# Last expert's tail: the final down-projection weights loaded in two halves, and the closing RMS norm merged into one pass and reordered across SP, ACT and DVE

A Trainium2 kernel in raw Bass, reviewed for correctness before it was run.

## The reference

~~~python
import jax, jax.numpy as jnp
from jax import lax
import numpy as np
D_MODEL = 1024
BATCH = 1
SEQ = 128
DEPTH = 1
DEC_BATCH = 1
DEC_SEQ = 512
PAST_LEN = 128
GRID_W = 64
D_CONV = D_MODEL // 2
CONV_GROUPS = 8
CONV_WIDTH = 3
GLA_HEADS = 4
GLA_DV = (D_MODEL - D_CONV) // GLA_HEADS
GLA_DK = GLA_DV // 2
GLA_DK_TOT = GLA_HEADS * GLA_DK
GLA_DV_TOT = GLA_HEADS * GLA_DV
GLA_LOW_RANK = 16
GLA_TAU = 16.0
GLA_CHUNK = 64
N_EXPERTS = 16
EC_CAPACITY_FACTOR = 2
D_EXPERT = 1024
N_MOD = 6
EPS = 1e-6
SPLIT_SIZES = (D_CONV, D_CONV, D_CONV, GLA_DK_TOT, GLA_DK_TOT, GLA_DV_TOT, GLA_DV_TOT, 2 * GLA_LOW_RANK)
P_TOT = 3 * D_CONV + 2 * GLA_DK_TOT + 2 * GLA_DV_TOT + 2 * GLA_LOW_RANK
kernel_name = "hybrid_conv_gla_ec_moe_diffusion_step"
def _rmsnorm(x, g):
    xf = x.astype(jnp.float32)
    r = lax.rsqrt(jnp.mean(xf * xf, axis=-1, keepdims=True) + EPS)
    return (xf * r).astype(x.dtype) * g
def _centred_conv3(u, w, bias):
    pad = [(0, 0)] * (u.ndim - 2) + [(1, 1), (0, 0)]
    up = jnp.pad(u, pad)
    L = u.shape[-2]
    return up[..., :L, :] * w[0] + up[..., 1:L + 1, :] * w[1] + up[..., 2:, :] * w[2] + bias
def _gla_chunked(q, k, v, log_a, s0):
    Bn, H, T, DK = q.shape
    DV = v.shape[-1]
    C = GLA_CHUNK
    N = T // C
    f32 = jnp.float32
    q = q.astype(f32).reshape(Bn, H, N, C, DK) * (DK ** -0.5)
    k = k.astype(f32).reshape(Bn, H, N, C, DK)
    v = v.astype(f32).reshape(Bn, H, N, C, DV)
    b = jnp.cumsum(log_a.astype(f32).reshape(Bn, H, N, C, DK), axis=3)
    b_last = b[:, :, :, -1:, :]
    q_d = q * jnp.exp(b)
    k_d = k * jnp.exp(-b)
    k_s = k * jnp.exp(b_last - b)
    mask = jnp.tril(jnp.ones((C, C), dtype=bool))
    att = jnp.where(mask, jnp.einsum('bhncd,bhnsd->bhncs', q_d, k_d), 0.0)
    o_intra = jnp.einsum('bhncs,bhnsv->bhncv', att, v)
    kv = jnp.einsum('bhncd,bhncv->bhndv', k_s, v)
    decay = jnp.exp(b_last[:, :, :, 0, :])
    def step(s, inp):
        q_n, dec_n, kv_n = inp
        o = jnp.einsum('bhcd,bhdv->bhcv', q_n, s)
        s = dec_n[..., None] * s + kv_n
        return s, o
    s_fin, o_inter = lax.scan(step, s0.astype(f32),
                              (jnp.moveaxis(q_d, 2, 0), jnp.moveaxis(decay, 2, 0), jnp.moveaxis(kv, 2, 0)))
    o = o_intra + jnp.moveaxis(o_inter, 0, 2)
    return o.reshape(Bn, H, T, DV), s_fin
def _gla_bidir(q, k, v, la_f, la_b, s_f, s_b):
    o_f, sf = _gla_chunked(q, k, v, la_f, s_f)
    fl = lambda t: jnp.flip(t, axis=2)
    o_b, sb = _gla_chunked(fl(q), fl(k), fl(v), fl(la_b), s_b)
    return o_f + fl(o_b), sf, sb
def _mixer(h, s_f, s_b, grid, w_in, w_conv, b_conv, w_a_up_f, b_a_f, w_a_up_b, b_a_b, g_gla_norm, w_out):
    Bn, T, _ = h.shape
    p = h @ w_in
    offs = []
    acc = 0
    for s in SPLIT_SIZES[:-1]:
        acc += s
        offs.append(acc)
    xb, xc, xv, q, k, v, og, a_low = jnp.split(p, offs, axis=-1)
    u = xc * xv
    if grid:
        rows = T // GRID_W
        y_a = _centred_conv3(u.reshape(Bn, rows, GRID_W, D_CONV), w_conv, b_conv).reshape(Bn, T, D_CONV)
    else:
        y_a = _centred_conv3(u, w_conv, b_conv)
    y_a = xb * y_a
    heads = lambda t, d: jnp.transpose(t.reshape(Bn, T, GLA_HEADS, d), (0, 2, 1, 3))
    la_f = jax.nn.log_sigmoid((a_low[..., :GLA_LOW_RANK] @ w_a_up_f + b_a_f).astype(jnp.float32)) / GLA_TAU
    la_b = jax.nn.log_sigmoid((a_low[..., GLA_LOW_RANK:] @ w_a_up_b + b_a_b).astype(jnp.float32)) / GLA_TAU
    o, sf, sb = _gla_bidir(heads(q, GLA_DK), heads(k, GLA_DK), heads(v, GLA_DV),
                           heads(la_f, GLA_DK), heads(la_b, GLA_DK), s_f, s_b)
    o = o * lax.rsqrt(jnp.mean(o * o, axis=-1, keepdims=True) + EPS) * g_gla_norm[None, :, None, :].astype(jnp.float32)
    o = jnp.transpose(o, (0, 2, 1, 3)).reshape(Bn, T, GLA_DV_TOT).astype(h.dtype)
    y_b = o * jax.nn.silu(og)
    return jnp.concatenate([y_a, y_b], axis=-1) @ w_out, sf, sb
def _ec_moe(h, w_router, w_gate, w_up, w_down):
    Bn, T, _ = h.shape
    cap = EC_CAPACITY_FACTOR * T // N_EXPERTS
    probs = jax.nn.softmax((h @ w_router).astype(jnp.float32), axis=-1)
    gates, idx = lax.top_k(jnp.swapaxes(probs, 1, 2), cap)
    bidx = jnp.arange(Bn)[:, None, None]
    xs = h[bidx, idx]
    a = jax.nn.silu(jnp.einsum('becd,edf->becf', xs, w_gate)) * jnp.einsum('becd,edf->becf', xs, w_up)
    y = jnp.einsum('becf,efd->becd', a, w_down) * gates[..., None].astype(h.dtype)
    return jnp.zeros_like(h).at[bidx, idx].add(y)
def _layer(x, mod, s_f, s_b, grid, g_norm1, g_norm2, w_in, w_conv, b_conv, w_a_up_f, b_a_f,
           w_a_up_b, b_a_b, g_gla_norm, w_out, w_router, w_gate, w_up, w_down):
    shift1, scale1, gate1, shift2, scale2, gate2 = jnp.split(mod, N_MOD, axis=-1)
    h = _rmsnorm(x, g_norm1) * (1.0 + scale1) + shift1
    m, sf, sb = _mixer(h, s_f, s_b, grid, w_in, w_conv, b_conv, w_a_up_f, b_a_f, w_a_up_b, b_a_b, g_gla_norm, w_out)
    x = x + gate1 * m
    h = _rmsnorm(x, g_norm2) * (1.0 + scale2) + shift2
    x = x + gate2 * _ec_moe(h, w_router, w_gate, w_up, w_down)
    return x, sf, sb
def setup_inputs(seed: int = 0) -> dict:
    key = jax.random.key(seed)
    ks = jax.random.split(key, 24)
    nrm = lambda k, shape, s: jax.random.normal(k, shape, jnp.float32) * s
    D = D_MODEL
    return {
        "x_prompt": nrm(ks[0], (BATCH, SEQ, D), 1.0),
        "x_sample": nrm(ks[1], (DEC_BATCH, DEC_SEQ, D), 1.0),
        "state_gla_fwd": nrm(ks[2], (DEC_BATCH, DEPTH, GLA_HEADS, GLA_DK, GLA_DV), 0.5),
        "state_gla_bwd": nrm(ks[3], (DEC_BATCH, DEPTH, GLA_HEADS, GLA_DK, GLA_DV), 0.5),
        "c": nrm(ks[4], (DEC_BATCH, D), 1.0),
        "c_ctx": nrm(ks[5], (D,), 1.0),
        "w_mod": nrm(ks[6], (DEPTH, D, N_MOD * D), 0.5 * D ** -0.5),
        "b_mod": nrm(ks[7], (DEPTH, N_MOD * D), 0.02),
        "g_norm1": 1.0 + nrm(ks[8], (DEPTH, D), 0.02),
        "g_norm2": 1.0 + nrm(ks[9], (DEPTH, D), 0.02),
        "w_in": nrm(ks[10], (DEPTH, D, P_TOT), D ** -0.5),
        "w_conv": nrm(ks[11], (DEPTH, CONV_WIDTH, D_CONV), CONV_WIDTH ** -0.5),
        "b_conv": nrm(ks[12], (DEPTH, D_CONV), 0.02),
        "w_a_up_f": nrm(ks[13], (DEPTH, GLA_LOW_RANK, GLA_DK_TOT), GLA_LOW_RANK ** -0.5),
        "b_a_f": 1.0 + nrm(ks[14], (DEPTH, GLA_DK_TOT), 0.5),
        "w_a_up_b": nrm(ks[15], (DEPTH, GLA_LOW_RANK, GLA_DK_TOT), GLA_LOW_RANK ** -0.5),
        "b_a_b": 1.0 + nrm(ks[16], (DEPTH, GLA_DK_TOT), 0.5),
        "g_gla_norm": 1.0 + nrm(ks[17], (DEPTH, GLA_HEADS, GLA_DV), 0.02),
        "w_out": nrm(ks[18], (DEPTH, D, D), D ** -0.5),
        "w_router": nrm(ks[19], (DEPTH, D, N_EXPERTS), D ** -0.5),
        "w_gate": nrm(ks[20], (DEPTH, N_EXPERTS, D, D_EXPERT), D ** -0.5),
        "w_up": nrm(ks[21], (DEPTH, N_EXPERTS, D, D_EXPERT), D ** -0.5),
        "w_down": nrm(ks[22], (DEPTH, N_EXPERTS, D_EXPERT, D), D_EXPERT ** -0.5),
        "g_final": 1.0 + nrm(ks[23], (D,), 0.02),
    }
def reference(x_prompt, x_sample, state_gla_fwd, state_gla_bwd, c, c_ctx, w_mod, b_mod, g_norm1, g_norm2,
              w_in, w_conv, b_conv, w_a_up_f, b_a_f, w_a_up_b, b_a_b, g_gla_norm, w_out, w_router,
              w_gate, w_up, w_down, g_final):
    n_ctx = x_prompt.shape[0]
    zero_state = jnp.zeros((n_ctx, GLA_HEADS, GLA_DK, GLA_DV), jnp.float32)
    xp = x_prompt
    xs = x_sample
    new_f, new_b = [], []
    for l in range(DEPTH):
        lw = (g_norm1[l], g_norm2[l], w_in[l], w_conv[l], b_conv[l], w_a_up_f[l], b_a_f[l],
              w_a_up_b[l], b_a_b[l], g_gla_norm[l], w_out[l], w_router[l], w_gate[l], w_up[l], w_down[l])
        mod_ctx = (jax.nn.silu(c_ctx) @ w_mod[l] + b_mod[l])[None, None, :]
        xp, sf, sb = _layer(xp, mod_ctx, zero_state, zero_state, False, *lw)
        new_f.append(sf)
        new_b.append(sb)
        mod_lat = (jax.nn.silu(c) @ w_mod[l] + b_mod[l])[:, None, :]
        xs, _, _ = _layer(xs, mod_lat, state_gla_fwd[:, l], state_gla_bwd[:, l], True, *lw)
    y_prompt = _rmsnorm(xp, g_final)
    y_sample = _rmsnorm(xs, g_final)
    new_state_gla_fwd = jnp.stack(new_f, axis=1)
    new_state_gla_bwd = jnp.stack(new_b, axis=1)
    return (y_prompt, y_sample, new_state_gla_fwd, new_state_gla_bwd)
_drawn_inputs = setup_inputs
def setup_inputs(seed=0):
    import zlib
    import numpy as np
    out = dict(_drawn_inputs(seed))
    spreads = {}
    factors = {'state_gla_fwd': 8.0,
     'state_gla_bwd': 8.0,
     'g_norm2': 7.779,
     'b_conv': 8.0,
     'g_gla_norm': 8.0,
     'g_final': 2.898}
    for name, (base, spread) in spreads.items():
        noise = np.random.default_rng([zlib.crc32(name.encode()), seed]).standard_normal(out[name].shape)
        drawn = base * np.exp(spread * noise) if base else spread * noise
        out[name] = __import__('jax').numpy.asarray(drawn.astype(out[name].dtype))
    for name, factor in factors.items():
        out[name] = (out[name] * factor).astype(out[name].dtype)
    return out
~~~

## The kernel before

This version passed the check below.

Parts that the change does not touch are left out, as marked.

~~~python
from contextlib import ExitStack
import concourse.bass as bass
from concourse import mybir
F32 = mybir.dt.float32
F32R = mybir.dt.float32r
U32 = mybir.dt.uint32
I32 = mybir.dt.int32
ALU = mybir.AluOpType
ACT = mybir.ActivationFunctionType
AX = mybir.AxisListType
P = 128
D = 1024
KC = D // P
T_LAT, T_CTX = 512, 128
T = T_LAT + T_CTX
NT = T // P
HALF = T // 2
GRID_W = 64
CH = D // 2 // P
H, DK, DV = 4, 64, 128
C = 64
NCH, NCH_LAT = T // C, T_LAT // C
LR = 16
TAU = 16.0
E = 16
CAP_L, CAP_C = 2 * T_LAT // E, 2 * T_CTX // E
SLOTS = CAP_L + CAP_C
NMOD = 6
EPS = 1e-6
P_TOT = 3 * 512 + 2 * H * DK + 2 * H * DV + 2 * LR
R_BMOD, R_G1, R_G2, R_C, R_CONV, R_BCONV, R_GLA, R_BA = 0, 48, 56, 64, 80, 92, 96, 100
R_ALL = 104
WORK = 16512
RING_SLOTS = 8
TURNS = RING_SLOTS + 2
RING_PLACES = (1, 2, 3, 7, 5, 0, 6, 4, 8, 9)
BY_ROWS = RING_PLACES.index(8)
SLOT = 4 * D * 4
RING = 229368 // 32 * 32 - RING_SLOTS * SLOT
A_X = WORK
A_G2B = A_X + 20480
A_GFIN = A_G2B + 8192
A_CONST = A_GFIN + 4096
A_P2 = A_CONST + 3776
assert A_CONST == A_X + 2 * SLOT
R_HT = RING
R_HLO = R_HT + 20480
R_U = R_HLO + 20480
R_QD = R_U + 10240
R_KD = R_QD + 10240
R_KST = R_KD + 10240
R_V = RING + 7 * SLOT
R_FIN = R_V + 10240
R_ALOW = R_FIN + 2048
P1_SLOTS = (5, 6, 0, 3, 7)
W_YT = A_P2
W_KS = W_YT + 10240
W_HI = W_YT + 20480
W_XR = W_HI + 16384
B_XS = A_P2
B_XT = B_XS + 8192
B_G = B_XT + 6144
B_GC = B_G + 2048
B_AT = B_GC + 2048
B_ATC = B_AT + 2048
B_YL = B_ATC + 1024
B_YC = B_YL + 4096
B_XGL = B_YC + 2048
B_XGC = B_XGL + 2048
B_G2L = B_XGC + 1024
B_G2C = B_G2L + 2048
B_GFL = B_G2C + 1024
B_GFC = B_GFL + 2048
B_ADD = B_GFC + 1024
B_GFIN = B_ADD + 1024
assert B_GFIN + 4096 <= RING and W_XR + 8192 <= RING
PAD = 32
def first_phase_jobs():
# ... lines 79 to 89 left out
KV_PAIRS = [(0, 7), (1, 6), (2, 5), (3, 4), (8, 9)]
JOBS = first_phase_jobs()
OPENED = ["q0", "q1", "k0"]
LATE = ["wo0", "oT4", "wo1", "x2T0", "wo2", "x2T1", "lg0", "lg1", "wo3", "x2T2", "lg2", "wo4", "x2T3", "lg3", "pT", "g1_1"]
HELD = {"q0": "modT3b", "q1": "modT3b", "k0": "modT3b", "mod5": "la2", "wo4": "pT"}
FORCED = {"o0": 1, "att2": 0, "rbT": 3, "o1": 2, "xb2": 3, "att3": 0, "wo3": 1, "x2T2": 0, "lg2": 2, "wo4": 3, "x2T3": 0, "lg3": 1, "g2_0": 2, "g2_1": 1, "x2T4": 2, "g1_1": 0, "ixT": 0, "lg4": 3, "pTc": 1, "ixTc": 3, "pcT": 1}
PAIR, BEFORE = {}, {}
# ... lines 97 to 100 left out
CLAIMS = claims_in_order()
# ... lines 102 to 113 left out
LAST_ON = place_jobs()
assert sorted(CLAIMS + [f"lp{t}" for t in range(NT)]) == sorted(JOBS)
QUARTERS = ["0a", "2a", "0b", "2b", "1a", "3a", "1b", "3b"]
MOD_ORDER = QUARTERS + [4, 9, 5, 10, 6, 11, 7, 8]
UNITS = ["mod0", "mod2", "qk", "mod1", "mod3", "v", "mod4", "mod9", "mod5", "xc", "xv", "mod10", "mod6", "og", "mod11",
         "mod7", "xb", "mod8", "wo0", "wo1"]
PLACES = [2, 5, 0, 1, 4, 1, 6, 0, 6, 0, 1, 6, 6, 0, 6, 1, 1, 0, 0, 1]
IN_COLS = {"xb": 0, "xc": 512, "xv": 1024, "qk": 1536, "v": 2048, "og": 2560}
CHUNK_UNITS = ["qk", "v", "xc", "xv", "og", "xb"]
QK_PARTS = {f"qk{q}": slice(2 * q, 2 * q + 2) for q in range(4)}
SPLITS = [(part, j) for part in QK_PARTS for j in range(3)] + [("qk", 3)]
SPLITS += [(name, j) for name in CHUNK_UNITS[1:] + ["wo0", "wo1"] for j in range(4)]
CHUNK_JOBS = {"qk": ("q0", "q1", "k0", "k1"), "v": ("v4",) * 4,
# ... lines 127 to 143 left out
def build(nc, x_prompt, x_sample, s_fwd, s_bwd, c, c_ctx, w_mod, b_mod, g_norm1, g_norm2, w_in, w_conv, b_conv,
# ... lines 145 to 147 left out
    with ctx:
        def at(name, offset, shape, dt=F32):
            return nc.alloc_sbuf_tensor_at(name, shape, dt, offset=offset)
        def sem(name):
            return ctx.enter_context(nc.semaphore(name))
# ... lines 153 to 250 left out
        RTK = B_YL
# ... lines 252 to 264 left out
        hn = nc.dram_tensor("hn", [T, D], F32, kind="Internal").ap()
        sums = nc.dram_tensor("sums", [T + PAD, D], F32, kind="Internal").ap()
# ... lines 267 to 269 left out
        pairs = [ctx.enter_context(nc.psum_tensor(f"pair{i}", [P, 2 * 512], F32)) for i in range(4)]
# ... lines 271 to 346 left out
        def claim(pe, name):
            if BEFORE[name]:
                for signal, value in read_by[BEFORE[name]]:
                    pe.wait_ge(signal, value)
            return pairs[PAIR[name]]
        def claim_last(pe, pair):
            for signal, value in read_by[LAST_ON[pair]]:
                pe.wait_ge(signal, value)
        def result(eng, name):
            eng.wait_ge(job_done, job(name) + 1)
# ... lines 357 to 377 left out
        def _(sp):
            def load_unit(n):
# ... lines 380 to 388 left out
                else:
                    src = w_in[0, :, IN_COLS[name]:IN_COLS[name] + 512]
                sp.dma_start(p1w[place][:, :, :], src.rearrange("(k p) n -> p k n", p=P)).then_inc(p1_full[place], 16)
            def load_mod_quarter(u):
                first = P * mod_chunks(u).start
# ... lines 394 to 400 left out
            for t in range(NT):
                src = x_sample[0, tile(t), :] if t < NT - 1 else x_prompt[0]
                sp.dma_start(x_sb[:, t, :], src).then_inc(x_in[t], 16)
            for q in range(4):
                load_mod_quarter(QUARTERS[2 * q])
# ... lines 406 to 434 left out
            for t in range(NT):
                src = x_sample[0, tile(t), :] if t < NT - 1 else x_prompt[0]
                sp.dma_start(x_sb[:, t, :], src).then_inc(x_in[t], 16)
            def load_rows(n):
                e, u = divmod(n, 6)
                half = u // 2 if u < 4 else u - 4
                w = (w_gate, w_up)[u % 2] if u < 4 else w_down
                src = w[0, e, half * 512:(half + 1) * 512, :]
                sp.dma_start(ring[n % TURNS].rearrange("p k n -> p (k n)"), src.rearrange("(p k) n -> p (k n)", p=P)
                             ).then_inc(w_full[n % TURNS], 16)
            def load_part(n, j):
                src = (w_gate, w_up)[n % 2][0, n // 6, n % 6 // 2 * 512:n % 6 // 2 * 512 + 512, :]
                sp.wait_ge(sums_out[j], 32)
                sp.wait_ge(job_done, job(f"x2T{j}") + 1)
                sp.dma_start(ring[n][:, j, :], src.rearrange("(p k) n -> p k n", p=P)[:, j, :]).then_inc(w_full[n], 16)
            def load_later(n):
                before, v = divmod(n - TURNS, 6)
                if v < 4:
                    sp.wait_ge(gu_used, 2 * before + 1 + v // 2)
# ... lines 454 to 468 left out
            sp.wait_ge(ctx_scaled, 1)
            sp.dma_start(hn[tile(NT - 1), :], xr[:, 0, :]).then_inc(hn_out[0], 16)
            load_rows(6)
            sp.wait_ge(x2c_ready, 2)
            load_rows(7)
            load_part(BY_ROWS, 3)
            sp.wait_ge(job_done, job("lg4") + 1)
            sp.wait_ge(sums_ctx, 32)
            load_rows(9)
            for n in range(TURNS, 6 * (E - 1)):
                load_later(n)
            sp.dma_start(gfin[:, :], g_final.partition_broadcast(P)).then_inc(gfin_in, 16)
            for n in range(6 * (E - 1), 6 * E):
                load_later(n)
            for t in range(NT):
                if t == 0:
                    sp.wait_ge(d_used, 2 * (E - 1))
                    sp.wait_ge(y_added, 16 * (E - 1))
                sp.dma_start(x_sb[:, t, :], sum_l[tile(t), :] if t < NT - 1 else sum_c[0:P, :]).then_inc(sums_back[t], 16)
            for t, signal, value in ((2, fin_ready, 1), (0, fin_scaled, 1), (3, fin_ready, 2), (1, fin_scaled, 2)):
                sp.wait_ge(signal, value)
                sp.dma_start(y_sample[0, tile(t), :], x_sb[:, t, :]).then_inc(fin_out, 16)
            sp.wait_ge(fin_scaled, 3)
            sp.dma_start(y_prompt[0], x_sb[:, 4, :]).then_inc(fin_out_c, 16)
            sp.wait_ge(fin_out, 64)
            sp.wait_ge(fin_out_c, 16)
            sp.wait_ge(last_out, 32)
        @block.gpsimd
        def _(pool):
            g = nc.gpsimd
            steps = [0]
            def link(ins):
                steps[0] += 1
                ins.then_inc(pool_chain, 1)
                pool.wait_ge(pool_chain, steps[0])
            g.memset(silu_c[:, :, :], 0.0).then_inc(const_ready, 1)
            g.memset(eps_col[:, :], EPS)
            g.memset(eps2_col[:, :], 2.0 * EPS)
            g.memset(half_col[:, :], -0.5)
# ... lines 508 to 537 left out
            for half in range(2):
# ... lines 539 to 541 left out
                pool.wait_ge(x_in[NT - 1], 32)
                g.tensor_tensor(x_sb[:, NT - 1, cols], x_sb[:, NT - 1, cols], xr[:, 0, cols], ALU.add).then_inc(x2c_ready, 1)
            pool.wait_ge(idx_ready, 1)
            pool.wait_ge(hn_out[0], 32)
            pool.wait_ge(hn_out[1], 32)
            g.indirect_dma_start(xs[0:CAP_L, 0, :], None, hn[0:T_LAT, :],
                                 bass.IndirectOffsetOnAxis(ap=gather_idx[0:CAP_L, 0:1], axis=0)).then_inc(xs_full[0], 16)
            c = slice(NT - 1, NT)
            pool.wait_ge(ss_ready, 2 * NT)
            link(g.tensor_scalar(rms[:, 1, c], rms[:, 0, c], EPS, None, ALU.add))
            g.tensor_tensor(rms[:, 3, c], rms[:, 1, c], half_col[:, :], ALU.pow).then_inc(rootc_ready, 1)
            pool.wait_ge(rootc_ready, 1)
            def gather_first():
                pool.wait_ge(idx_ready, 2)
                pool.wait_ge(hn_out[0], 48)
                g.indirect_dma_start(xs[CAP_L:SLOTS, 0, :], None, hn[:, :],
                                     bass.IndirectOffsetOnAxis(ap=first_ctx[0:CAP_C, 0:1], axis=0)).then_inc(xs_ctx, 16)
            def gather(e):
# ... lines 560 to 562 left out
                if e >= 3:
                    pool.wait_ge(xs_turned, e - 2)
                g.indirect_dma_start(xs[:, e % 2, :], None, hn[:, :],
                                     bass.IndirectOffsetOnAxis(ap=gather_idx[:, e:e + 1], axis=0)
                                     ).then_inc(xs_full[e % 2], 16)
            def add_rows(e):
                pool.wait_ge(yl_ready, e + 1)
                pool.wait_ge(yc_ready, e + 1)
                if e:
                    pool.wait_ge(y_added, 16 * e)
                g.indirect_dma_start(sums, bass.IndirectOffsetOnAxis(ap=gather_idx[0:SLOTS, e:e + 1], axis=0), y_rows[:, :], None,
                                     compute_op=ALU.add).then_inc(y_added, 16)
            gather_first()
            gather(1)
            pool.wait_ge(idx_ready, 3)
            for t in range(NT - 1):
                pool.wait_ge(sums_out[t], 32)
            pool.wait_ge(sums_ctx, 32)
            for e in range(E - 1):
                if e + 2 < E:
                    gather(e + 2)
                add_rows(e)
            pool.wait_ge(y_added, 16 * (E - 1))
            g.indirect_dma_start(left_l[:, :], None, rows_l,
                                 bass.IndirectOffsetOnAxis(ap=row_l[:, E - 1:E], axis=0)).then_inc(left_in, 16)
            g.indirect_dma_start(left_c[:, :], None, rows_c,
                                 bass.IndirectOffsetOnAxis(ap=left_row_c[:, 0:1], axis=0)).then_inc(left_in, 16)
            pool.wait_ge(gfin_in, 16)
            for i, t in enumerate((0, 1, 3, 4)):
                pool.wait_ge(sums_back[t], 48 if t < NT - 1 else 32)
                g.tensor_tensor(final_gain[:, i, :], x_sb[:, t, :], gfin[:, :], ALU.mult).then_inc(fin_pool, 1)
            pool.wait_ge(fin_out, 64)
            pool.wait_ge(last_ready, 1)
            g.indirect_dma_start(y_sample[0].rearrange("t (b n) -> (t b) n", b=2),
                                 bass.IndirectOffsetOnAxis(ap=row_l[:, E - 1:E], axis=0), y_l[:, :], None
                                 ).then_inc(last_out, 16)
            pool.wait_ge(fin_out_c, 16)
            pool.wait_ge(last_ready, 2)
            g.indirect_dma_start(y_prompt[0].rearrange("t (b n) -> (t b) n", b=4),
                                 bass.IndirectOffsetOnAxis(ap=row_c[:, E - 1:E], axis=0), y_c[:, :], None,
                                 bounds_check=4 * T_CTX - 1, oob_is_err=False).then_inc(last_out, 16)
        @block.scalar
        def _(act):
            a = nc.scalar
            steps = [0]
            def link(ins):
                steps[0] += 1
                ins.then_inc(act_chain, 1)
                act.wait_ge(act_chain, steps[0])
            for r0, width, src in (
                (R_C, P, c[0].rearrange("(r p) -> r p", p=P)),
                (R_C + KC, P, c_ctx.rearrange("(r p) -> r p", p=P)),
# ... lines 615 to 621 left out
            ):
                act.dma_start(param_rows[r0:r0 + src.shape[0], 0:width], src).then_inc(prm_in, 16)
            act.dma_start(param_rows[R_BA:R_BA + H, DK:P], b_a_b[0].rearrange("(h d) -> h d", d=DK)).then_inc(prm_in, 16)
            act.wait_ge(const_ready, 2)
            a.activation(smax[:, 0, 0:1], one_col[:, 0:1], ACT.Sqrt)
            def mod_row(u):
                pp = result(act, f"mod{u}")
# ... lines 629 to 633 left out
            def square_sum(t):
                a.activation(xr[:, t % 2, :], x_sb[:, t, :], ACT.Square, scale=D ** -0.5, accum_out=rms[:, 0, t:t + 1]
                             ).then_inc(ss_ready, 1)
            for t in range(NT):
# ... lines 638 to 641 left out
            act.wait_ge(ss_ready, NT)
            a.activation(rms[:, 2, :], rms[:, 0, :], ACT.Sqrt, bias=eps_col[:, 0:1]).then_inc(root_ready, 1)
            act.wait_ge(param_ready, 1)
            act.wait_ge(const_ready, 1)
# ... lines 646 to 719 left out
            def decay(h):
# ... lines 721 to 726 left out
                link(a.activation(work_b[:, :], work_b[:, :], ACT.Exp, scale=-1.0))
                a.activation(work_b[:, :], work_b[:, :], ACT.Ln, bias=one_col[:, 0:1]).then_inc(softplus_ready, 1)
                act.wait_ge(cum_ready, 2 * (h + 1))
                a.activation(work_a[:, :], work_b[:, :], ACT.Exp, scale=1.0 / TAU).then_inc(exp_b_ready, 1)
# ... lines 731 to 775 left out
            def centre_tap(j):
                act.wait_ge(u_ready, j + 1)
                a.activation(yT[:, j, :], u_sb[:, j, :], ACT.Identity,
                             scale=param[:, R_CONV + CH + j:R_CONV + CH + j + 1],
                             bias=param[:, R_BCONV + j:R_BCONV + j + 1]).then_inc(conv_mid, 1)
            decay(3)
            mod_row(6)
# ... lines 783 to 837 left out
            def o_square(t):
# ... lines 839 to 845 left out
                act.wait_ge(o_sq, t + 1)
                a.activation(hrms[:, 2, :], hrms[:, 0, :], ACT.Sqrt, bias=eps2_col[:, 0:1]).then_inc(o_root, 1)
            def mixed_hi(t):
                act.wait_ge(yb_ready, t + 1)
# ... lines 850 to 869 left out
            def second_norm(t):
                act.wait_ge(x2_ready, 2 * t + 2)
                square_sum(t)
                act.wait_ge(ss_ready, NT + t + 1)
                a.activation(rms[:, 2, t:t + 1], rms[:, 0, t:t + 1], ACT.Sqrt, bias=eps_col[:, 0:1]).then_inc(root_ready, 1)
            def store_rows(t):
                act.wait_ge(xr_ready, NT + t + 1)
                act.dma_start(hn[tile(t), :], xr[:, t % 2, :]).then_inc(hn_out[t % 2], 16)
                act.dma_start(sum_l[tile(t), :], x_sb[:, t, :]).then_inc(sums_out[t], 16)
            def h2_turn(t, half=0):
                pp = result(act, f"x2T{t}")
# ... lines 881 to 916 left out
            ctx_half(1)
            for v, (dst, n) in enumerate(((gate_l, 2), (gate_c, 4))):
                pp = result(act, f"g2_{v}")
                for b in range(n):
# ... lines 921 to 929 left out
            a.activation(xr[:, 0, :].rearrange("p (h j q) -> p h j q", h=2, j=4),
                         x_sb[:, NT - 1, :].rearrange("p (h q j) -> p h j q", h=2, j=4), ACT.Copy,
                         scale=rms[:, 5, NT - 1:NT]).then_inc(ctx_scaled, 1)
            act.wait_ge(smax_ready, 2)
            a.activation(probs[:, NT - 1, :], probs[:, NT - 1, :], ACT.Exp).then_inc(exp_ready, 1)
            def first_tokens():
                for kk in range(KC):
                    act.wait_ge(xTp_done, kk // 4 + 1)
                    ins = a.activation(xT[:, 0, kk, 0:CAP_L], xT_ps(kk)[:, 0:CAP_L], ACT.Identity,
                                       bias=mod[:, 3 * KC + kk, 0:1], scale=scale2[:, kk, 0:1])
                    ins.then_inc(xT_first if kk < KC - 1 else xT_lat, 1)
            def tokens(e, k):
                act.wait_ge(xs_lat, e)
                for kk in range(KC):
                    ins = a.activation(xT[:, k % 2, kk, 0:CAP_L], xT[:, k % 2, kk, 0:CAP_L], ACT.Identity,
                                       bias=mod[:, 3 * KC + kk, 0:1], scale=scale2[:, kk, 0:1])
                ins.then_inc(xT_lat, 1)
            def final_root(lo, hi):
                act.wait_ge(fss_ready, hi)
                a.activation(rms[:, 2, lo:hi], rms[:, 0, lo:hi], ACT.Sqrt, bias=eps_col[:, 0:1]).then_inc(froot_ready, 1)
            def final_scaled(t, i):
                act.wait_ge(finv_ready, 1 if t < 3 else 2)
                act.wait_ge(fin_pool, i + 1)
                a.activation(x_sb[:, t, :], final_gain[:, i, :], ACT.Copy, scale=rms[:, 5, t:t + 1]).then_inc(fin_scaled, 1)
            def last_square(kind):
                y, left = ((y_l, left_l), (y_c, left_c))[kind]
                act.wait_ge(last_added, kind + 1)
                a.activation(left[:, :], y[:, :], ACT.Square, scale=D ** -0.5,
                             accum_out=last[:, 0, kind:kind + 1]).then_inc(last_sq, 1)
            def last_sqrt(kind):
                act.wait_ge(last_sum, kind + 1)
                a.activation(last[:, 2, kind:kind + 1], sums_ps[kind], ACT.Sqrt, bias=eps_col[:, 0:1]
                             ).then_inc(last_root, 1)
            def final_squares(lo, hi):
                for t in range(lo, hi):
                    act.wait_ge(sums_back[t], 48 if t < NT - 1 else 32)
                    if t >= 2:
                        act.wait_ge(fss_ready, t - 1)
                    a.activation(xs_square[:, t % 2, :], x_sb[:, t, :], ACT.Square, scale=D ** -0.5,
                                 accum_out=rms[:, 0, t:t + 1]).then_inc(fss_ready, 1)
            def expert(e, k):
                if 0 < k < E - 1:
                    tokens(e + 1, k + 1)
                act.wait_ge(gul_done, e + 1)
                a.activation(in_fours(act_l[:, :]), gate_ps.rearrange("p (q j) -> p j q", j=4), ACT.Silu).then_inc(silu_lat, 1)
                if k == E - 1:
                    final_squares(0, 1)
                act.wait_ge(gu_used, 2 * e + 2)
                a.activation(in_fours(act_c[64:P, :]), ctx_ps[0:64, :].rearrange("p (q j) -> p j q", j=4), ACT.Silu
                             ).then_inc(silu_ctx, 1)
                if k == 0:
                    tokens(e + 1, k + 1)
                if k == E - 1:
                    a.activation(smax[:, 0, 0:1], one_col[:, 0:1], ACT.Sqrt)
                    final_squares(1, 3)
                    final_root(0, 3)
                    final_squares(3, NT)
                    final_root(3, NT)
                    final_scaled(0, 0)
                    last_square(0)
                    final_scaled(1, 1)
                    last_sqrt(0)
                    final_scaled(4, 3)
                    last_square(1)
                    last_sqrt(1)
            first_tokens()
            act.dma_start(sum_c[0:P, :], x_sb[:, NT - 1, :]).then_inc(sums_ctx, 16)
            act.dma_start(sum_c[P:P + PAD, :], x_sb[0:PAD, NT - 1, :]).then_inc(sums_ctx, 16)
            for e in range(E):
                expert(e, e)
        @block.vector
        def _(dve):
            v = nc.vector
            steps = [0]
            def link(ins):
# ... lines 1005 to 1008 left out
            v.tensor_copy(param[:, 0:R_ALL], pp[:, 0:R_ALL]).then_inc(param_ready, 1)
            def inverse_after(r, cols, mean, ready=None):
                link(v.reciprocal(r[:, 3, cols], r[:, 2, cols]))
                link(v.scalar_tensor_tensor(out=r[:, 4, cols], in0=r[:, 3, cols], scalar=-0.5, in1=r[:, 3, cols],
# ... lines 1013 to 1015 left out
                ins = v.scalar_tensor_tensor(out=r[:, 5, cols], in0=r[:, 4, cols], scalar=1.5, in1=r[:, 3, cols],
                                             op0=ALU.add, op1=ALU.mult)
                if ready is None:
                    link(ins)
                else:
                    ins.then_inc(ready, 1)
                    dve.wait_ge(ready, 1 if cols.start == 0 else 2)
            def mean_square(cols, ready):
                v.tensor_scalar(rms[:, 1, cols], rms[:, 0, cols], 1.0 / D, EPS, ALU.mult, ALU.add).then_inc(ready, 1)
            def inverse_of(r, cols, eps):
                link(v.reciprocal(r[:, 3, cols], r[:, 2, cols]))
# ... lines 1027 to 1038 left out
            def normalise(t):
                v.tensor_scalar(xr[:, t % 2, :].rearrange("p (h j q) -> p h j q", h=2, j=4),
                                x_sb[:, t, :].rearrange("p (h q j) -> p h j q", h=2, j=4), rms[:, 5, t:t + 1], None, ALU.mult
                                ).then_inc(xr_ready, 1)
            def modulation(u):
# ... lines 1044 to 1046 left out
                src = pp[:, 0:n * P].rearrange("p (j g r) -> p j r g", j=n, g=4)[:, :, 0:2, :]
                v.tensor_reduce(mod[:, cols, :], src, AX.X, ALU.add).then_inc(mod_sum, 1)
                dve.wait_ge(mod_sum, MOD_ORDER.index(u) + 1)
                bias = second[:, u - 6, :] if u in (6, 7, 8, 9) else param[:, R_BMOD + cols.start:R_BMOD + cols.stop]
                v.tensor_tensor(mod[:, cols, :], mod[:, cols, :], bias.unsqueeze(2).to_broadcast([P, n, 2]),
                                ALU.add).then_inc(mod_ready, 1)
            def scales(dst, chunk, g_row, u, lo, hi):
                dve.wait_ge(mod_ready, u)
                v.scalar_tensor_tensor(out=dst[:, lo:hi, :], in0=mod[:, chunk + lo:chunk + hi, :], scalar=1.0,
# ... lines 1056 to 1059 left out
            for t in range(NT):
                v.tensor_scalar(xn[:, t, :], x_sb[:, t, :], rms[:, 5, t:t + 1], None, ALU.mult).then_inc(xr_ready, 1)
            def tile_high(t):
                pp = result(dve, f"xT{t}")
# ... lines 1064 to 1267 left out
            STEPS = 2 * NCH_LAT
# ... lines 1269 to 1370 left out
            for t in range(NT - 1):
# ... lines 1372 to 1375 left out
                for half in range(2):
# ... lines 1377 to 1380 left out
                    dve.wait_ge(wo_read, 2 * t + half + 1)
                    v.tensor_tensor(x_sb[:, t, cols], x_sb[:, t, cols], xr[:, t % 2, cols], ALU.add).then_inc(x2_ready, 1)
                if t + 2 < NT:
                    mixed_lo(t + 2)
# ... lines 1385 to 1396 left out
            router_row(NT - 2)
            def softmax(lo, hi, turn):
                tiles = slice(lo, hi)
                dve.wait_ge(lg_ready, hi)
                link(v.tensor_reduce(smax[:, 0, tiles], logits[:, tiles, :], AX.X, ALU.max))
                v.tensor_tensor(probs[:, tiles, :], logits[:, tiles, :],
# ... lines 1403 to 1415 left out
                else:
                    v.tensor_copy(probsT[:, lo * P:hi * P], pp[0:E, 0:P]).then_inc(probsT_ready, 1)
                dve.wait_ge(probsT_ready, turn)
            def largest(rows, cap, top_v, top_i):
# ... lines 1420 to 1456 left out
            link(v.tensor_scalar(rms[:, 4, c], rms[:, 4, c], -0.5, 1.5, ALU.mult, ALU.add))
            v.tensor_tensor(rms[:, 5, c], rms[:, 3, c], rms[:, 4, c], ALU.mult).then_inc(rootc_ready, 1)
            dve.wait_ge(rootc_ready, 2)
            router_row(NT - 1)
# ... lines 1461 to 1479 left out
            def first_ctx_tokens():
                dve.wait_ge(xT_lat, 1)
                dve.wait_ge(xTc_done, 1)
                src = pairs[2][:, :].rearrange("p (b n) -> p b n", b=2)[:, :, 0:4 * SLOTS].rearrange(
                    "p b (k s) -> p b k s", s=SLOTS)[:, :, :, CAP_L:SLOTS]
                dst = xT[:, 0, :, CAP_L:SLOTS].rearrange("p (b k) s -> p b k s", b=2)
                by = lambda ap: ap.rearrange("p (b k) v -> p b k v", b=2).to_broadcast([P, 2, 4, CAP_C])
                v.tensor_tensor(dst, src, by(scale2[:, :, 1:2]), ALU.mult).then_inc(xT_ctx, 1)
                dve.wait_ge(xT_ctx, 1)
                v.tensor_tensor(dst, dst, by(mod[:, 3 * KC:4 * KC, 1:2]), ALU.add).then_inc(xT_ctx, 1)
            def turned(dst, src, s, n):
                for r in range(4):
                    ins = v.transpose(dst[32 * r:32 * r + 32, :, 32 * s:32 * s + 32],
                                      src[32 * s:32 * s + 32, :].rearrange("p (k r c) -> p r k c", k=n, r=4)[:, r, :, :])
                return ins
            def tokens(e, k):
# ... lines 1496 to 1516 left out
            def expert(e, k):
                if 0 < k < E - 1:
                    tokens(e + 1, k + 1)
                dve.wait_ge(silu_lat, e + 1)
                v.tensor_tensor(in_fours(act_l[:, :]), in_fours(act_l[:, :]), up_ps.rearrange("p (q j) -> p j q", j=4), ALU.mult
                                ).then_inc(act_l_ready, 1)
                dve.wait_ge(act_l_ready, e + 1)
                for s in range(4):
                    ins = turned(aT, act_l, s, 4)
                    if s % 2:
                        ins.then_inc(aT_ready, 1)
                dve.wait_ge(silu_ctx, e + 1)
                v.tensor_tensor(in_fours(act_c[0:64, :]), in_fours(act_c[64:P, :]),
                                ctx_ps[64:P, :].rearrange("p (q j) -> p j q", j=4), ALU.mult).then_inc(act_c_ready, 1)
                dve.wait_ge(act_c_ready, e + 1)
                for s in range(2):
                    ins = turned(aTc, act_c, s, 4)
                ins.then_inc(aTc_ready, 1)
                if k == 0:
                    tokens(e + 1, k + 1)
                if k == E - 1:
                    dve.wait_ge(froot_ready, 1)
                    inverse_after(rms, slice(0, 3), rms[:, 0, 0:3], finv_ready)
                    finish_third()
                dve.wait_ge(dl_done, e + 1)
                if e:
                    dve.wait_ge(y_added, 16 * e)
                scaled(e, 0).then_inc(yl_ready, 1)
                if k == E - 1:
                    last_sums(0)
                    dve.wait_ge(froot_ready, 2)
                    inverse_after(rms, slice(3, NT), rms[:, 0, 3:NT], finv_ready)
                    finish_fourth()
                dve.wait_ge(d_used, 2 * e + 2)
                scaled(e, 1).then_inc(yc_ready, 1)
                if k == E - 1:
                    last_sums(1)
                    last_inverse(0)
                    last_rows(0)
                    last_inverse(1)
                    last_rows(1)
            def last_sums(kind):
                y, left, ready = ((y_l, left_l, yl_ready), (y_c, left_c, yc_ready))[kind]
                dve.wait_ge(left_in, 32)
                dve.wait_ge(ready, E)
                v.tensor_tensor(y[:, :], y[:, :], left[:, :], ALU.add).then_inc(last_added, 1)
            def last_inverse(kind):
                dve.wait_ge(last_sum, kind + 1)
                dve.wait_ge(last_root, kind + 1)
                inverse_after(last, slice(kind, kind + 1), sums_ps[kind])
            def last_rows(kind):
                y, row = ((y_l, gfin_l), (y_c, gfin_c))[kind]
                dve.wait_ge(tables_ready, 2)
                v.scalar_tensor_tensor(out=y[:, :], in0=y[:, :], scalar=last[:, 5, kind:kind + 1],
                                       in1=row[:, :], op0=ALU.mult, op1=ALU.mult).then_inc(last_ready, 1)
            def finish_third():
                v.scalar_tensor_tensor(out=x_sb[:, 2, :], in0=x_sb[:, 2, :], scalar=rms[:, 5, 2:3], in1=gfin[:, :],
                                       op0=ALU.mult, op1=ALU.mult).then_inc(fin_ready, 1)
            def finish_fourth():
                dve.wait_ge(fin_pool, 3)
                v.tensor_scalar(x_sb[:, 3, :], final_gain[:, 2, :], rms[:, 5, 3:4], None, ALU.mult).then_inc(fin_ready, 1)
            def spread(dst_l, dst_c, row):
                for b in range(2):
                    v.tensor_copy(dst_l[64 * b:64 * b + 64, :], row(0)[64 * b:64 * b + 64, 512 * b:512 * b + 512])
                for b in range(4):
                    ins = v.tensor_copy(dst_c[32 * b:32 * b + 32, :], row(1)[32 * b:32 * b + 32, 256 * b:256 * b + 256])
                return ins
            dve.wait_ge(hn_out[0], 48)
            for b in range(2):
                v.tensor_copy(add_l[64 * b:64 * b + 64, :].rearrange("p (c n) -> p c n", c=2),
                              ident[64 * b:64 * b + 64, 64 * b:64 * b + 64].unsqueeze(1).to_broadcast([64, 2, 64]))
            for b in range(4):
                ins = v.tensor_copy(add_c[32 * b:32 * b + 32, :].rearrange("p (c n) -> p c n", c=4),
# ... lines 1590 to 1594 left out
            for e in range(E):
                if e == E - 1:
                    dve.wait_ge(gfin_in, 16)
                    spread(gfin_l, gfin_c, lambda kind: gfin).then_inc(tables_ready, 1)
                expert(e, e)
        @block.tensor
        def _(pe):
# ... lines 1602 to 1985 left out
            def weights(e, k, u):
                n = 6 * k + u
                slot = n % TURNS
                count = 16 * (n // TURNS + 1) + (48 if slot == BY_ROWS else 0)
                pe.wait_ge(w_full[slot], count)
                return ring[slot]
            def last_sum_of(kind):
# ... lines 1993 to 1996 left out
            def expert(e, k):
                xt = xT[:, k % 2]
                turns = k == E - 1
                def context_products(half):
                    if half == 0:
                        pe.wait_ge(xT_ctx, 2 * e + 2)
                    for j in range(4):
                        for g in range(4):
                            n, w = g % 2, gate_up[half][g // 2]
                            ins = mm(ctx_ps[32 * g:32 * g + 32, :], xt[:, 4 * half + j, CAP_L:96], w[:, j, n * 512:(n + 1) * 512],
                                     start=half == 0 and j == 0, stop=half == 1 and j == 3)
                    ins.then_inc(gu_used, 1)
                if k > 0:
                    pe.wait_ge(xT_lat, e + 1)
                    pe.wait_ge(aT_ready, 2 * e)
                    pe.wait_ge(aTc_ready, e)
                gate_up = [None, None]
                for half in range(2):
                    wg, wu = gate_up[half] = weights(e, k, 2 * half), weights(e, k, 2 * half + 1)
# ... lines 2016 to 2040 left out
                    claim_last(pe, 3)
                if not turns:
                    for half in range(2):
                        context_products(half)
                if k > 0:
                    pe.wait_ge(yl_ready, e)
                    pe.wait_ge(yc_ready, e)
                down = [None, None]
                for fh in range(2):
                    pe.wait_ge(aT_ready, 2 * e + fh + 1)
                    wd = down[fh] = weights(e, k, 4 + fh)
                    for j in range(4):
                        for n in range(2):
                            r = 64 * n
                            ins = mm(y_ps[0][r:r + 64, :], aT[:, j, 64 * fh:64 * fh + 64], wd[:, j, n * 512:(n + 1) * 512],
                                     start=fh == 0 and j == 0, stop=fh == 1 and j == 3)
                ins.then_inc(dl_done, 1)
                pe.wait_ge(aTc_ready, e + 1)
                for fh in range(2):
                    for j in range(4):
                        if k == E - 1 and (fh, j) == (1, 3):
                            last_sum_of(0)
                        for b in range(4):
                            ins = mm(y_ps[1][32 * b:32 * b + 32, 0:256], aTc[:, j, 32 * fh:32 * fh + 32],
                                     down[fh][:, j, 256 * b:256 * b + 256], start=fh == 0 and j == 0,
                                     stop=fh == 1 and j == 3)
                    ins.then_inc(d_used, 1)
            pe.wait_ge(pads_zero, 1)
# ... lines 2069 to 2078 left out
_INS = ["x_prompt", "x_sample", "state_gla_fwd", "state_gla_bwd", "c", "c_ctx", "w_mod", "b_mod", "g_norm1", "g_norm2",
        "w_in", "w_conv", "b_conv", "w_a_up_f", "b_a_f", "w_a_up_b", "b_a_b", "g_gla_norm", "w_out", "w_router",
        "w_gate", "w_up", "w_down", "g_final"]
_OUTS = [(1, T_CTX, D), (1, T_LAT, D), (1, 1, H, DK, DV), (1, 1, H, DK, DV)]
def kernel(**inputs):
# ... lines 2084 to 2088 left out
    for name in _INS:
        a = np.ascontiguousarray(inputs[name])
        arrays[f"in_{name}"] = a
        args.append(nc.dram_tensor(f"in_{name}", a.shape, mybir.dt.from_np(a.dtype), kind="ExternalInput").ap())
    for i, shape in enumerate(_OUTS):
        args.append(nc.dram_tensor(f"out_{i}", shape, F32, kind="ExternalOutput").ap())
# ... lines 2095 to 2098 left out
~~~

## The change

The tail of the last expert is rearranged so that the running sums return to `x_sb` before the last block of `w_down` is fetched. That block now arrives in two halves, so the PE can start on the first two row groups while the rest is in flight. The final norm takes its squares earlier on ACT, uses one root and one inverse for all five tiles, and scales tiles 0, 1, 3 and 4 on ACT, leaving tile 2 to DVE. The second half signals through the `w_full` semaphore of the last expert's first gate block, raised by 16 beyond its usual count.

~~~diff
--- before.py
+++ after.py
@@ -34,8 +34,9 @@
 RING_SLOTS = 8
 TURNS = RING_SLOTS + 2
 RING_PLACES = (1, 2, 3, 7, 5, 0, 6, 4, 8, 9)
 BY_ROWS = RING_PLACES.index(8)
+LAST_GATE = 16 * (6 * (E - 1) // TURNS + 1)
 SLOT = 4 * D * 4
 RING = 229368 // 32 * 32 - RING_SLOTS * SLOT
 A_X = WORK
 A_G2B = A_X + 20480
@@ -477,19 +478,26 @@
             load_rows(9)
             for n in range(TURNS, 6 * (E - 1)):
                 load_later(n)
             sp.dma_start(gfin[:, :], g_final.partition_broadcast(P)).then_inc(gfin_in, 16)
-            for n in range(6 * (E - 1), 6 * E):
+            for n in range(6 * (E - 1), 6 * E - 1):
                 load_later(n)
+            def load_last_half(half, signal):
+                src = w_down[0, E - 1, 512:1024, :].rearrange("(p k) n -> p k n", p=P)
+                sp.dma_start(ring[(6 * E - 1) % TURNS][:, 2 * half:2 * half + 2, :], src[:, 2 * half:2 * half + 2, :]
+                             ).then_inc(signal, 16)
             for t in range(NT):
                 if t == 0:
                     sp.wait_ge(d_used, 2 * (E - 1))
                     sp.wait_ge(y_added, 16 * (E - 1))
                 sp.dma_start(x_sb[:, t, :], sum_l[tile(t), :] if t < NT - 1 else sum_c[0:P, :]).then_inc(sums_back[t], 16)
-            for t, signal, value in ((2, fin_ready, 1), (0, fin_scaled, 1), (3, fin_ready, 2), (1, fin_scaled, 2)):
+            load_last_half(0, w_full[(6 * E - 1) % TURNS])
+            sp.wait_ge(w_full[6 * (E - 1) % TURNS], LAST_GATE)
+            load_last_half(1, w_full[6 * (E - 1) % TURNS])
+            for t, signal, value in ((0, fin_scaled, 1), (1, fin_scaled, 2), (3, fin_scaled, 3), (2, fin_ready, 1)):
                 sp.wait_ge(signal, value)
                 sp.dma_start(y_sample[0, tile(t), :], x_sb[:, t, :]).then_inc(fin_out, 16)
-            sp.wait_ge(fin_scaled, 3)
+            sp.wait_ge(fin_scaled, 4)
             sp.dma_start(y_prompt[0], x_sb[:, 4, :]).then_inc(fin_out_c, 16)
             sp.wait_ge(fin_out, 64)
             sp.wait_ge(fin_out_c, 16)
             sp.wait_ge(last_out, 32)
@@ -581,17 +589,19 @@
             for e in range(E - 1):
                 if e + 2 < E:
                     gather(e + 2)
                 add_rows(e)
+            def times_gain(i, t):
+                pool.wait_ge(sums_back[t], 48 if t < NT - 1 else 32)
+                g.tensor_tensor(final_gain[:, i, :], x_sb[:, t, :], gfin[:, :], ALU.mult).then_inc(fin_pool, 1)
             pool.wait_ge(y_added, 16 * (E - 1))
             g.indirect_dma_start(left_l[:, :], None, rows_l,
                                  bass.IndirectOffsetOnAxis(ap=row_l[:, E - 1:E], axis=0)).then_inc(left_in, 16)
             g.indirect_dma_start(left_c[:, :], None, rows_c,
                                  bass.IndirectOffsetOnAxis(ap=left_row_c[:, 0:1], axis=0)).then_inc(left_in, 16)
             pool.wait_ge(gfin_in, 16)
-            for i, t in enumerate((0, 1, 3, 4)):
-                pool.wait_ge(sums_back[t], 48 if t < NT - 1 else 32)
-                g.tensor_tensor(final_gain[:, i, :], x_sb[:, t, :], gfin[:, :], ALU.mult).then_inc(fin_pool, 1)
+            for i, t in ((0, 0), (1, 1), (2, 3), (3, 4)):
+                times_gain(i, t)
             pool.wait_ge(fin_out, 64)
             pool.wait_ge(last_ready, 1)
             g.indirect_dma_start(y_sample[0].rearrange("t (b n) -> (t b) n", b=2),
                                  bass.IndirectOffsetOnAxis(ap=row_l[:, E - 1:E], axis=0), y_l[:, :], None
@@ -943,13 +953,13 @@
                 for kk in range(KC):
                     ins = a.activation(xT[:, k % 2, kk, 0:CAP_L], xT[:, k % 2, kk, 0:CAP_L], ACT.Identity,
                                        bias=mod[:, 3 * KC + kk, 0:1], scale=scale2[:, kk, 0:1])
                 ins.then_inc(xT_lat, 1)
-            def final_root(lo, hi):
-                act.wait_ge(fss_ready, hi)
-                a.activation(rms[:, 2, lo:hi], rms[:, 0, lo:hi], ACT.Sqrt, bias=eps_col[:, 0:1]).then_inc(froot_ready, 1)
+            def final_root():
+                act.wait_ge(fss_ready, NT)
+                a.activation(rms[:, 2, 0:NT], rms[:, 0, 0:NT], ACT.Sqrt, bias=eps_col[:, 0:1]).then_inc(froot_ready, 1)
             def final_scaled(t, i):
-                act.wait_ge(finv_ready, 1 if t < 3 else 2)
+                act.wait_ge(finv_ready, 1)
                 act.wait_ge(fin_pool, i + 1)
                 a.activation(x_sb[:, t, :], final_gain[:, i, :], ACT.Copy, scale=rms[:, 5, t:t + 1]).then_inc(fin_scaled, 1)
             def last_square(kind):
                 y, left = ((y_l, left_l), (y_c, left_c))[kind]
@@ -969,28 +979,28 @@
                                  accum_out=rms[:, 0, t:t + 1]).then_inc(fss_ready, 1)
             def expert(e, k):
                 if 0 < k < E - 1:
                     tokens(e + 1, k + 1)
+                if k == E - 1:
+                    final_squares(0, 1)
                 act.wait_ge(gul_done, e + 1)
                 a.activation(in_fours(act_l[:, :]), gate_ps.rearrange("p (q j) -> p j q", j=4), ACT.Silu).then_inc(silu_lat, 1)
                 if k == E - 1:
-                    final_squares(0, 1)
+                    final_squares(1, NT)
                 act.wait_ge(gu_used, 2 * e + 2)
                 a.activation(in_fours(act_c[64:P, :]), ctx_ps[0:64, :].rearrange("p (q j) -> p j q", j=4), ACT.Silu
                              ).then_inc(silu_ctx, 1)
                 if k == 0:
                     tokens(e + 1, k + 1)
                 if k == E - 1:
                     a.activation(smax[:, 0, 0:1], one_col[:, 0:1], ACT.Sqrt)
-                    final_squares(1, 3)
-                    final_root(0, 3)
-                    final_squares(3, NT)
-                    final_root(3, NT)
+                    final_root()
                     final_scaled(0, 0)
+                    final_scaled(1, 1)
+                    final_scaled(3, 2)
+                    final_scaled(4, 3)
                     last_square(0)
-                    final_scaled(1, 1)
                     last_sqrt(0)
-                    final_scaled(4, 3)
                     last_square(1)
                     last_sqrt(1)
             first_tokens()
             act.dma_start(sum_c[0:P, :], x_sb[:, NT - 1, :]).then_inc(sums_ctx, 16)
@@ -1527,27 +1537,25 @@
                         ins.then_inc(aT_ready, 1)
                 dve.wait_ge(silu_ctx, e + 1)
                 v.tensor_tensor(in_fours(act_c[0:64, :]), in_fours(act_c[64:P, :]),
                                 ctx_ps[64:P, :].rearrange("p (q j) -> p j q", j=4), ALU.mult).then_inc(act_c_ready, 1)
+                if k == E - 1:
+                    dve.wait_ge(froot_ready, 1)
+                    inverse_after(rms, slice(0, NT), rms[:, 0, 0:NT], finv_ready)
                 dve.wait_ge(act_c_ready, e + 1)
                 for s in range(2):
                     ins = turned(aTc, act_c, s, 4)
                 ins.then_inc(aTc_ready, 1)
                 if k == 0:
                     tokens(e + 1, k + 1)
                 if k == E - 1:
-                    dve.wait_ge(froot_ready, 1)
-                    inverse_after(rms, slice(0, 3), rms[:, 0, 0:3], finv_ready)
                     finish_third()
                 dve.wait_ge(dl_done, e + 1)
                 if e:
                     dve.wait_ge(y_added, 16 * e)
                 scaled(e, 0).then_inc(yl_ready, 1)
                 if k == E - 1:
                     last_sums(0)
-                    dve.wait_ge(froot_ready, 2)
-                    inverse_after(rms, slice(3, NT), rms[:, 0, 3:NT], finv_ready)
-                    finish_fourth()
                 dve.wait_ge(d_used, 2 * e + 2)
                 scaled(e, 1).then_inc(yc_ready, 1)
                 if k == E - 1:
                     last_sums(1)
@@ -1569,13 +1577,11 @@
                 dve.wait_ge(tables_ready, 2)
                 v.scalar_tensor_tensor(out=y[:, :], in0=y[:, :], scalar=last[:, 5, kind:kind + 1],
                                        in1=row[:, :], op0=ALU.mult, op1=ALU.mult).then_inc(last_ready, 1)
             def finish_third():
+                dve.wait_ge(finv_ready, 1)
                 v.scalar_tensor_tensor(out=x_sb[:, 2, :], in0=x_sb[:, 2, :], scalar=rms[:, 5, 2:3], in1=gfin[:, :],
                                        op0=ALU.mult, op1=ALU.mult).then_inc(fin_ready, 1)
-            def finish_fourth():
-                dve.wait_ge(fin_pool, 3)
-                v.tensor_scalar(x_sb[:, 3, :], final_gain[:, 2, :], rms[:, 5, 3:4], None, ALU.mult).then_inc(fin_ready, 1)
             def spread(dst_l, dst_c, row):
                 for b in range(2):
                     v.tensor_copy(dst_l[64 * b:64 * b + 64, :], row(0)[64 * b:64 * b + 64, 512 * b:512 * b + 512])
                 for b in range(4):
@@ -2049,8 +2055,10 @@
                 for fh in range(2):
                     pe.wait_ge(aT_ready, 2 * e + fh + 1)
                     wd = down[fh] = weights(e, k, 4 + fh)
                     for j in range(4):
+                        if k == E - 1 and (fh, j) == (1, 2):
+                            pe.wait_ge(w_full[6 * (E - 1) % TURNS], LAST_GATE + 16)
                         for n in range(2):
                             r = 64 * n
                             ins = mm(y_ps[0][r:r + 64, :], aT[:, j, 64 * fh:64 * fh + 64], wd[:, j, n * 512:(n + 1) * 512],
                                      start=fh == 0 and j == 0, stop=fh == 1 and j == 3)
~~~

## The check

The check is the build for the chip, then a run in the instruction-level simulator with its race detector on. The run must end, and the outputs must be finite and agree with the reference within bounds. The ways it can end:

A. it passes
B. a data race: two accesses to the same memory (SBUF, PSUM or DRAM) that nothing orders, a PSUM bank conflict among them
C. a semaphore race: a wait that different increments can meet, or an increment or clear that is not ordered with a wait and can change what the wait sees
D. deadlock or hang: instructions wait on each other for ever, whether the build finds the cycle, the simulator stops, or the run times out
E. NaN or inf turns up in an output or on the way
F. wrong values: finite, but they differ from the reference by more than the check allows
G. a read of memory that was never written or still holds another tile's data, or an access out of bounds
H. the build refuses the kernel: no space, an operand or instruction that the hardware rules do not allow, or a check of the builder such as low-precision accumulation
I. the chip stops the program with an error

## The review, before the run

**Weight semaphores (highest risk).** `TURNS` is 10, so block 90 uses slot 0 and block 95 uses slot 5. `w_full[0]` receives ten loads, blocks 0 to 90, which is 160 and equals `LAST_GATE`. The second half raises it to 176, the value the PE awaits at `(fh, j) == (1, 2)`.

The PE's earlier wait for block 90 is at 160. Increments of the second half could confuse that wait only if they landed before load 90 finished. SP excludes this with `sp.wait_ge(w_full[6 * (E - 1) % TURNS], LAST_GATE)` before issuing. The late increment is still unordered with the PE's wait at 160, but the 160 it needs is already complete. `w_full[5]` gets nine full loads plus the first half, 160, which matches `weights(15, 15, 5)`.

**Ring slot 5.** Its previous block is 85, the first up half of expert 14, released at `gu_used` 29. The new helper has no wait of its own. It follows the `x_sb` loop, whose first trip waits `d_used` at 30, later in PE order than `gu_used` 30. The halves write `k` 0..1 and 2..3 with the same `(p k) n` layout as `load_rows`. The PE reads `j` 0 and 1 after the first wait and 2 and 3 after the second. The context products reuse the slot later in PE order.

**x_sb reload.** Tiles 0..3 and 4 lie over ring places 8 and 9, which hold blocks 88 and 89. These are the down weights of expert 14, so `d_used` 30 frees them, as before.

**xs_square written earlier.** The view itself is not shown; taken as lying over `xs`, `final_squares(1, NT)` no longer follows `gu_used` 32, which used to imply that the context rows of expert 15 had been read. Another chain remains. `sums_back` follows `y_added` 240, which needs `add_rows(14)`, hence `yl_ready` and `yc_ready` at 15. DVE issues those after `tokens(15, 15)` in expert 14, so all reads of `xs` precede the squares. `fss_ready` waits of 1, 2 and 3 protect the two alternating buffers.

**Deadlock.** ACT now waits for `sums_back[0]` before the last latent Silu. That needs only work of expert 14 on PE, DVE and Pool, plus SP loads whose waits end at `gu_used` 29 and `d_used` 30. DVE waits `froot_ready` before turning `act_c`. ACT reaches `final_root` after `gul_done` and `gu_used` 32, neither of which needs DVE's part of expert 15 beyond that point. ACT then waits `finv_ready` 1, given by DVE after `froot_ready`. `last_square(0)` needs `last_added`, which follows `dl_done`; the PE reaches that before it stops in `last_sum_of(0)`. No cycle appears.

**Counts.** `fin_scaled` rises to 4: tiles 0, 1, 3, 4, matching SP's waits 1, 2, 3 and 4. `fin_ready` rises once and SP waits for 1. `finv_ready` rises once; `inverse_after` with `cols.start == 0` waits for 1. `froot_ready` also rises once, with no visible wait for 2 left. `fin_out` still reaches 64.

**In-place scaling.** Tile 3 moves to ACT with `final_scaled(3, 2)`. `fin_pool` 3 marks Pool's read of that tile, and `fss_ready` 5 marks ACT's. DVE touches only tile 2, which Pool does not read; ACT's square of it precedes `froot_ready`.

**PSUM.** The moved work uses SBUF. `silu_ctx` comes later, but it was already unordered with the latent down products. `last_sqrt(0)` still precedes `last_square(1)` in ACT order, so the order relative to the second sum remains.

**Numerics and build.** The arithmetic is the same over wider column ranges. The new DMA pattern is 128 partitions by two contiguous rows. No new operand kind appears.

The least trusted place is the borrowed `w_full[0]`: it rests on how the detector judges a later increment against an earlier threshold wait. SP's wait makes the increments totally ordered.

A 86%, B 5%, C 4%, D 2%, E 0.5%, F 1%, G 0.5%, H 0.5%, I 0.5%

Forecast: A.

## The result

The version passed the check. It also gave the right result on a Trainium2 chip.

## Which parts matter

Each of these was run through the same check:

- the change without its part at lines 1547 to 2053 (from `dve.wait_ge(froot_ready, 2)`) of the kernel before: failed with a data race ("RaceCondition: Single-core race (core 0) / READ(ring5_132) without proper synchronization with prior op WRITE(ring5_132) that updates w_full0 to 176, but this READ only waited on w_full0 >= 160. The prior op is SDMA packets on HWDGE queue of SP (qSPDynamicHW) engines 0,1,2,3,4,5,6,7,8,9,10,11,12,13,14,15 (#159 on engine 0). / Prior Instruction I-457 :  SP DMACopy wait:S[w_full0]>=160 out=[dt.float32@ring5_132_set+2048:[[4096, 128], [1, 2048]]] in=[dt.float32@in_w_down_set+16254976:[[4096, 128], [1, 2048]]] queue=qSPDynamicHW mode=Copy oob_is_err=True cce")

## Why

**The split down block.** Block 95 (`6 * E - 1`) uses `ring[5]`, since `TURNS` is 10. Its two halves signal different semaphores: the first `w_full[5]`, the second `w_full[0]`. The new PE wait covers the second half before row group 2 is read:

`pe.wait_ge(w_full[6 * (E - 1) % TURNS], LAST_GATE + 16)`

This is the place a run decides. With the last part of the change left out, which contains this wait, the check stopped on a race. It named a read of `ring5_132`, a write that takes `w_full0` to 176, and a reader that "only waited on w_full0 >= 160".

The address in the message fits. The destination offset 2048 is `k = 2`. The source offset 16254976 is 15·1024·1024 + 512·1024 + 2048, which is expert 15, row 512, `k = 2`. So the unordered pair is the second half against PE reads of that slot. The PE's earlier wait for block 90 at 160 did not cover it.

**The counts.** Blocks 0, 10, …, 90 raise `w_full[0]` ten times, to 160, which is `LAST_GATE`; the second half makes 176. Slot 0 is not `BY_ROWS` (that is 8), so no extra 48 applies. `w_full[5]` gets nine full loads and the first half, 160, the value `weights` asks for at n = 95.

**The borrowed semaphore.** SP issues the second half only after `sp.wait_ge(w_full[6 * (E - 1) % TURNS], LAST_GATE)`, so none of its increments can stand in for one of block 90's. Without that wait, the PE's wait at 160 could be met before the gate block had landed. The Trainium skill's page "DMA: Bandwidth & Descriptors" describes this hazard for two DMAs in flight on one semaphore. A version without SP's wait: not run.

**Reuse of slot 5.** `load_last_half` has no wait for the slot. Block 85, the first up half of expert 14, held it before. SP has already passed `sp.wait_ge(d_used, 2 * (E - 1))`, and in PE code the gate, up and context products of expert 14 stand before the down products that raise `d_used` to 30. The printed branch of `load_later` gives the same cover earlier: for block 94 it waits `gu_used` at 29, the count it would have asked for block 95.

**The merged norm.** `froot_ready` and `finv_ready` now rise once each. `final_root` waits `fss_ready` at `NT`, `inverse_after` on columns 0 to 4 waits `finv_ready` at 1, and both `final_scaled` and `finish_third` wait for 1. `fin_scaled` rises four times, for tiles 0, 1, 3 and 4, against SP's waits of 1 to 4; `fin_ready` rises once for tile 2. An old wait for 2 on `froot_ready` would never be met. The partial version still held one, but its run ended on the race first, so that hang was not run.

**The wait cycle.** On DVE, the wait on `froot_ready` now stands before the turning of `act_c`. On ACT, `final_root` stands after the wait for `gu_used` 32 and before any `final_scaled`. The products behind `gu_used` 32 read gate and up weights and `xT`, not the turned `act_c`, so no cycle shows.

**Not settled.** Only one part was left out in a run, and it also holds the removal of `finish_fourth` and the new wait in `finish_third`. The overlay of `xs_square`, the body of `last_sum_of` and the order of the last expert's context products are in omitted lines. Whether the tail is faster is not shown.

## On a chip

The version gave the right result on a Trainium2 chip, so its values there are shown, though not under every DMA timing. The Trainium skill's page "DMA: Bandwidth & Descriptors" says the engines of one DMA finish independently and nothing orders DMAs across engines. Freedom from stale weights therefore rests on the waits at 160 and 176 in the code rather than on the one result.

## The review in hindsight

The forecast was right. The deciding step was counting both semaphores: `w_full[0]` at 160 and then 176, `w_full[5]` at 160, and seeing that "SP excludes this with" its own wait at `LAST_GATE`. The run with the last part left out bears out the other half of that step. It failed exactly where the PE held only the wait at 160 on `w_full0`.

The review named the borrowed `w_full[0]` as the least trusted place, and its doubt about the detector was settled by the pass.

One phrase is loose. "The context products reuse the slot later in PE order" holds for the down products of the context rows, not for the function `context_products`. `context_products` reads `gate_up`, blocks 90 to 93 in slots 0 to 3. What reads slot 5 again is the later loop over `aTc` with `down[fh]`. The conclusion stands, because that loop follows the wait at 176 in PE order.

The review took `xs_square` as lying over `xs` and said that this view is not shown; its chain through `y_added` 240 holds for that case as far as the printed lines show, the body of `tokens` on DVE being left out.

## What to carry to other kernels

When one buffer's load is split and a part signals through another buffer's semaphore, check that every reader of that part stands behind a wait at the raised count. Here a wait on the same semaphore at its old value, 160 where 176 was needed, was reported as a race. Check also that the earlier DMA on the borrowed semaphore is complete before the new one is issued, since partial completions of two DMAs in flight can together meet a count meant for the first.
